# A change to a kernel

A Trainium2 kernel in Tile. Each change is traced through the code before it is run; then its result is given, and at the end why.

## The inputs

From the reference program:

~~~python
D_MODEL = 1024
BATCH = 1
SEQ = 512
DEPTH = 1
DEC_BATCH = 1
DEC_SEQ = 256
PAST_LEN = 128
N_META = 16
NORM_EPS = 1e-6
SSM_WIDTH = D_MODEL // 2
SSM_GROUP = 16
SSM_GROUPS = SSM_WIDTH // SSM_GROUP
SSM_STATE = 64
SSM_DT_MIN = 1e-3
SSM_DT_MAX = 1e-1
RET_HEADS = 4
RET_QK_DIM = 128
RET_V_DIM = 2 * RET_QK_DIM
RET_QK_WIDTH = RET_HEADS * RET_QK_DIM
RET_V_WIDTH = RET_HEADS * RET_V_DIM
RET_CHUNK = 128
ROPE_BASE = 10000.0
D_FF = ((-(-8 * D_MODEL // 3) + 255) // 256) * 256
IN_SPLITS = (SSM_WIDTH, RET_QK_WIDTH, RET_QK_WIDTH, RET_V_WIDTH, RET_V_WIDTH, D_MODEL, D_MODEL)
IN_WIDTH = sum(IN_SPLITS)
IN_SPLIT_POINTS = tuple(sum(IN_SPLITS[:i + 1]) for i in range(len(IN_SPLITS) - 1))
kernel_name = "hybrid_s5_retention_encoder"
_drawn_inputs = setup_inputs
def setup_inputs(seed: int = 0) -> dict:
    key = jax.random.key(seed)
    ks = jax.random.split(key, 24)
    f32 = jnp.float32
    def normal(k, shape):
        return jax.random.normal(k, shape, f32)
    def dense(k, fan_in, fan_out):
        return normal(k, (DEPTH, fan_in, fan_out)) * fan_in ** -0.5
    def gain(k, shape):
        return 1.0 + 0.02 * normal(k, shape)
    ssm_shape = (DEPTH, 2, SSM_GROUPS, SSM_STATE)
    b_shape = (DEPTH, 2, SSM_GROUPS, SSM_STATE, SSM_GROUP)
    c_shape = (DEPTH, 2, SSM_GROUPS, SSM_GROUP, SSM_STATE)
    n_idx = jnp.arange(SSM_STATE, dtype=f32)
    heads = jnp.arange(RET_HEADS, dtype=f32)
    decay_init = jnp.log(2.0 ** (5.0 + heads) - 1.0)
    return {
        "x_prompt": normal(ks[0], (BATCH, SEQ, D_MODEL)),
        "x_sample": normal(ks[1], (DEC_BATCH, DEC_SEQ, D_MODEL)),
        "meta_tokens": 0.5 * normal(ks[2], (N_META, D_MODEL)),
        "norm_mix_g": gain(ks[3], (DEPTH, D_MODEL)),
        "w_in": dense(ks[4], D_MODEL, IN_WIDTH),
        "ssm_lam_re": -0.5 + 0.01 * normal(ks[5], ssm_shape),
        "ssm_lam_im": jnp.pi * n_idx + 0.01 * normal(ks[6], ssm_shape),
        "ssm_log_step": jax.random.uniform(ks[7], (DEPTH, 2, SSM_GROUPS), f32,
                                           math.log(SSM_DT_MIN), math.log(SSM_DT_MAX)),
        "ssm_b_re": normal(ks[8], b_shape) * (2 * SSM_GROUP) ** -0.5,
        "ssm_b_im": normal(ks[9], b_shape) * (2 * SSM_GROUP) ** -0.5,
        "ssm_c_re": 0.5 * normal(ks[10], c_shape),
        "ssm_c_im": 0.5 * normal(ks[11], c_shape),
        "ssm_d": normal(ks[12], (DEPTH, SSM_WIDTH)),
        "w_ssm_glu": dense(ks[13], SSM_WIDTH, 2 * D_MODEL),
        "ret_decay_logit": decay_init + 0.01 * normal(ks[14], (DEPTH, 2, RET_HEADS)),
        "w_ret_out": dense(ks[15], RET_V_WIDTH, D_MODEL),
        "w_out": dense(ks[16], D_MODEL, D_MODEL),
        "norm_ffn_g": gain(ks[17], (DEPTH, D_MODEL)),
        "w_ffn_in": dense(ks[18], D_MODEL, 2 * D_FF),
        "w_ffn_out": dense(ks[19], D_FF, D_MODEL),
        "norm_final_g": gain(ks[20], (D_MODEL,)),
    }
def setup_inputs(seed=0):
    import zlib
    import numpy as np
    out = dict(_drawn_inputs(seed))
    spreads = {}
    factors = {'norm_mix_g': 3.965, 'ssm_lam_re': 8.0, 'norm_ffn_g': 4.087, 'norm_final_g': 2.958}
    for name, (base, spread) in spreads.items():
        noise = np.random.default_rng([zlib.crc32(name.encode()), seed]).standard_normal(out[name].shape)
        drawn = base * np.exp(spread * noise) if base else spread * noise
        out[name] = jnp.asarray(drawn.astype(out[name].dtype))
    for name, factor in factors.items():
        out[name] = (out[name] * factor).astype(out[name].dtype)
    return out
~~~

## The kernel

This version passes the check below. Parts that the changes do not touch are left out, as marked.

~~~python
import math
from collections import deque
import concourse.bass as bass
import concourse.tile as tile
from concourse import mybir
from concourse.masks import make_identity
F32 = mybir.dt.float32
F32R = mybir.dt.float32r
I32 = mybir.dt.int32
AF = mybir.ActivationFunctionType
ALU = mybir.AluOpType
PSUM = bass.MemoryType.PSUM
DRAM = bass.MemoryType.DRAM
D = 1024
NM = 16
SP = 512
SS = 256
NT = SP + SS
NA = NT + NM
KT = D // 128
H = 4
DV = 256
G = 32
DFF = 2816
KF = DFF // 128
EPS = 1e-6
MAGIC = 12582912.0
QSCALE = 128 ** -0.5
SPILL = 10
WR = 3
WH = 6
EARLY = (1, 2)
AH = 6
# ... lines 34 to 45 stand in the diff
SEQ = 'B Z0 A D KS VM F V0 KL QD F C F F V1 F V2 KT S2 F F KU ST QL KR F F O2 S1 VL F Z2 F QU S0 O1 QR F DL Z1 QS F O0 F ZL'
HALF = 3.84
E_T = (0, 0.794)
R_T = (13, 0.997)
D_T = (15, 0.629)
X_T = (45, 1.361)
S_T = (12, 5.4)
T_FREE = 82.607
C_DT = 2.446
Y_T = (73, 3.91)
N0 = 11
def build(nc, tc, I, O):
    V = nc.vector
    A = nc.scalar
    P = nc.gpsimd
    T = nc.tensor
    def pool(name, bufs=1, side=None, space=None):
        kw = {}
        if space is not None:
            kw["space"] = space
        if side is not None:
            kw["side"] = side
        if space is not DRAM:
            kw["reuse_waits"] = "tile"
        return tc.tile_pool(name=name, bufs=bufs, **kw)
    def raw(t):
        return t.bitcast(F32)
    def mm3(out, l, r, start, stop):
        T.matmul(out, l[0], r[0], start=start, stop=False)
        T.matmul(out, l[0], r[1], start=False, stop=False)
        T.matmul(out, l[1], r[0], start=False, stop=stop)
    def mm(out, l, r, start=True, stop=True):
        T.matmul(out, l, r, start=start, stop=stop)
    def tt(e, out, a, b, op):
        e.tensor_tensor(out=out, in0=a, in1=b, op=op)
    def ts(e, out, a, s1, op0, s2=None, op1=None):
        if op1 is None:
            e.tensor_scalar(out=out, in0=a, scalar1=s1, scalar2=None, op0=op0)
        else:
            e.tensor_scalar(out=out, in0=a, scalar1=s1, scalar2=s2, op0=op0, op1=op1)
    def stt(out, a, s, b, op0, op1):
        V.scalar_tensor_tensor(out=out, in0=a, scalar=s, in1=b, op0=op0, op1=op1)
    def act(out, a, f, **kw):
        A.activation(out=out, in_=a, func=f, **kw)
    C3, C4 = P, P
    MUL, ADD, SUB = ALU.mult, ALU.add, ALU.subtract
    ctx = []
    def enter(cm):
        p = cm.__enter__()
        ctx.append(cm)
        return p
    def leave(cm):
        ctx.remove(cm)
        cm.__exit__(None, None, None)
    dr = enter(pool("dr", space=DRAM))
    uscr = dr.tile([512, 8, 99], F32, name="uscr")
    yscr = dr.tile([512, 8, 97], F32, name="yscr")
    kdscr = dr.tile([G, 16, 15, 16], F32, name="kdscr")
    fbscr = dr.tile([G // 4, 128, 2, 4, 128], F32, name="fbscr")
    kqscr = dr.tile([2 * H, 128, NA], F32, name="kqscr")
    vscr = dr.tile([H, 128, 6, DV], F32, name="vscr")
    vmscr = dr.tile([H, 2 * NM, DV], F32, name="vmscr")
    zscr = dr.tile([H, 128, 6, DV], F32, name="zscr")
    tabscr = dr.tile([H, 128, 6, 256], F32, name="tabscr")
    gascr = dr.tile([KT, 128, NT], F32, name="gascr")
    gbscr = dr.tile([KT, 128, NT], F32, name="gbscr")
    pp_cm = pool("pp", bufs=2, space=PSUM)
    pp = enter(pp_cm)
    p1_cm = pool("p1", bufs=4, space=PSUM)
    p1 = enter(p1_cm)
    def pair():
        return pp.tile([128, 2, 512], F32, name="pair", tag="pair")
    def single():
        return p1.tile([128, 512], F32, name="single", tag="single")
    cp = enter(pool("cp"))
    ident = cp.tile([128, 128], F32, name="ident")
    make_identity(nc, ident)
    mhalf = cp.tile([128, 8], F32, name="mhalf")
    P.memset(mhalf, -0.5)
    zero8 = cp.tile([128, 8], F32, name="zero8")
# ... lines 126 to 129 left out
    def load(src, p=None):
# ... lines 131 to 134 left out
        nc.sync.dma_start(out=r, in_=src)
        return r
    def convert(x, eng=V, p=wk, bufs=WH, tag="w"):
        hi = p.tile([128, 512], F32R, name="whi", tag=tag + "hi", bufs=bufs)
        lo = p.tile([128, 512], F32R, name="wlo", tag=tag + "lo", bufs=bufs)
        act(hi, x, AF.Copy)
        tt(eng, lo, x, raw(hi), SUB)
        return hi, lo
    def whole(src, **kw):
        box = []
        def first():
            box.append(load(src))
            return convert(box[0][:, 0:512], **kw)
        return [first, lambda: convert(box[0][:, 512:1024], **kw)]
    class Ops:
        def __init__(self, src, ahead):
            self.src, self.q, self.ahead = src, deque(), ahead
        def fill(self, n):
            while len(self.q) < n:
                f = next(self.src, None)
# ... lines 155 to 188 left out
    def ret_unit(j):
        es = [(V, P)[b] for b in RS[(j - 44) // 2]]
# ... lines 191 to 193 left out
        def p1():
# ... lines 195 to 197 left out
            tt(es[0], a21, a21, a22, ADD)
            tt(es[1], a11, a21, a11, SUB)
            return w
        def p2():
            a11, a12, a21, a22 = pieces()
            w = convert(a12)
            tt(es[2], a12, a12, a11, SUB)
            return w
        def p6():
            a11, a12, a21, a22 = pieces()
            w = convert(a11)
            tt(es[3], a11, a22, a11, SUB)
# ... lines 210 to 284 left out
    def rstd_from(part, ss, p, n=1):
        r, v, y = (p.tile([128, n], F32, name=m, tag=f"{m}{n}", bufs=3) for m in ("rstd", "rvar", "rtmp"))
        if n == 1:
            ts(P, v, ss, 1.0 / D, MUL, part, ADD)
        else:
            ts(P, v, ss, 1.0 / D, MUL)
            tt(P, v, v, part, ADD)
# ... lines 292 to 305 left out
    n1 = [n1p.tile([128, KT, n], F32R, name=f"n1{s}") for s, n in (("hi", NA + NM), ("lo", NA))]
# ... lines 307 to 361 left out
    def s5_params():
# ... lines 363 to 365 left out
        V.tensor_copy(out=dt, in_=prm[:, 2, :])
# ... lines 367 to 375 left out
        def angle():
# ... lines 377 to 407 left out
            for _ in range(2):
# ... lines 409 to 427 left out
        def powers():
            for st, n in ((1, 1), (2, 2), (4, 4)):
                ts_ = [x0.tile([128, 4, G], F32, name="pq", tag="pq", bufs=4)[:, :n] for _ in range(4)]
# ... lines 431 to 433 left out
                for t, a, b in zip(ts_, (xr, xi, xr, xi), (ar, ai_, ai_, ar)):
                    tt(V, t, a, b, MUL)
                    yield
                tt(V, pw[:, 0, st + 1:st + 1 + n, :], ts_[0], ts_[1], SUB)
                yield
                tt(V, pw[:, 1, st + 1:st + 1 + n, :], ts_[2], ts_[3], ADD)
                yield
        bts = [x0.tile([128, G, 16], F32, name="bt", tag="bt", bufs=2) for _ in range(2)]
        def inputs():
            t1, t2, t3, t4, cr, ci, nr = (tmp() for _ in range(7))
            ai = pw[:, 1, 1, :]
            yield from chain(
                lambda: ts(V, nr, pw[:, 0, 1, :], -1.0, ADD),
                lambda: tt(V, t2, ai, li, MUL),
                lambda: tt(V, t3, ai, lr, MUL),
                lambda: tt(V, t1, nr, lr, MUL),
                lambda: tt(V, t4, nr, li, MUL),
                lambda: tt(V, t1, t1, t2, ADD),
                lambda: tt(V, t3, t3, t4, SUB),
                lambda: tt(V, cr, t1, den, MUL),
                lambda: tt(V, ci, t3, den, MUL))
# ... lines 455 to 489 left out
    xts = [x0.tile([128, D], F32, name="xt", tag="xt", bufs=7) for _ in range(7)]
    nxs = [x0.tile([128, D], F32, name="nx", tag="nx", bufs=7) for _ in range(7)]
    rows = [128] * 6 + [NM]
    def load_x(i):
        src = I["meta"]
        if i < 6:
            src = I["xp"][128 * i:128 * i + 128] if i < 4 else I["xs"][128 * (i - 4):128 * (i - 4) + 128]
        nc.sync.dma_start(out=xts[i][:rows[i]], in_=src)
# ... lines 498 to 538 left out
    def n1_hi(i):
        for hf, ps in enumerate(halves[i]):
            act(n1_part(i, hf)[0], ps, AF.Copy)
    def n1_lo(i):
        for hf, ps in enumerate(halves[i]):
            hi, lo = n1_part(i, hf)
            tt(V, lo, ps, raw(hi), SUB)
            if i == 6:
                tt(V, n1[0][:, hf * 4:hf * 4 + 4, NA:], ps, raw(hi), SUB)
# ... lines 548 to 555 left out
    def proj_block(ps, w, c0, width, kt=KT, act_src=n1, wofs=0, by_pass=False):
        if by_pass:
            for n, (i, j) in enumerate(((0, 0), (1, 0), (0, 1))):
# ... lines 559 to 567 left out
    def proj_fm(ps, w, meta=0, **kw):
# ... lines 569 to 587 left out
    def step(n):
        for _ in range(n):
# ... lines 590 to 667 left out
    def e_lane():
# ... lines 669 to 677 left out
        es = {0: gbank(0, pwE, 0, Bb, False)}
        ets = {}
        yield
        es[1] = gbank(1, pwE, 0, Bb, False)
        ets[0] = transposed(es[0])
# ... lines 683 to 685 left out
        for b in range(NB):
            if b + 2 < NB:
                es[b + 2] = gbank(b + 2, pwE, 0, Bb, False)
            if b + 1 < NB:
                ets[b + 1] = transposed(es.pop(b + 1))
# ... lines 691 to 706 left out
    def scan_lane():
        Xf = X.rearrange("p r g c -> p (r g) c")
        A8f = sc[:, 0:128].rearrange("p (k x) -> p k x", k=2)
        def step(dst, src, nseq, parts):
# ... lines 711 to 715 left out
            tt(V, pv, seqs(src)[:, :, None, :].to_broadcast(sh),
               A8f[:parts, None].to_broadcast(sh), MUL)
            d = seqs(dst)
            tt(V, d, d, pv[:, :, 0, :], ADD)
            dv = (X[:parts, :, :, dst:dst + 65 * (nseq - 1) + 1:65] if nseq > 1
                  else X[:parts, :, :, dst:dst + 1])
# ... lines 722 to 724 left out
        V.tensor_copy(out=X[0:64, :, :, 66:67], in_=X[0:64, :, :, 1:2])
# ... lines 726 to 771 left out
    def y_lane():
# ... lines 773 to 798 left out
        for _ in lanes["r"]:
# ... lines 800 to 836 left out
    def decay_params():
# ... lines 838 to 846 left out
        V.reciprocal(out=z, in_=z)
# ... lines 848 to 864 left out
        for j, (src, c) in enumerate(((lf, 1.0), (lf, -1.0), (lf, 255.0), (lb, 1.0), (lb, -1.0), (lb, 256.0))):
            ts(V, dcols[:, j, :], src, c, MUL)
# ... lines 867 to 899 left out
    B11, B21, T1, T2, B22, T3, T4 = range(7)
    nops = {B11: quarter(0, 0), B21: quarter(1, 0), B22: quarter(1, 1), T1: quarter(0, 1)}
    def rsum(out, op, c, eng):
        hi, lo = (raw(x[:, c]) for x in nops[op])
        tt(eng, out, hi, lo, ADD)
    def n1_split(op, c, x, eng=V):
        hi, lo = nops[op]
        act(hi[:, c], x, AF.Copy)
        tt(eng, lo[:, c], x, raw(hi[:, c]), SUB)
    def sums_lane():
        for c in range(4):
            x, y = (tc_.tile([128, 384], F32, name=n, tag=n) for n in ("sx", "sy"))
            rsum(y, T1, c, P)
            rsum(x, B22, c, P)
            tt(P, x, x, y, SUB)
            rsum(y, B11, c, P)
            yield
            n1_split(T3, c, x)
            tt(P, y, y, x, ADD)
            hi, lo = (raw(t[:, c]) for t in nops[B21])
            tt(P, x, hi, y, SUB)
            tt(P, x, x, lo, ADD)
            yield
            n1_split(T2, c, y)
            n1_split(T4, c, x)
# ... lines 925 to 942 left out
    def run_event(name):
        nonlocal tn1, tc_
        if name == "free":
            for n in "es":
                for _ in lanes[n]:
# ... lines 948 to 952 left out
            for op in (T4, T3, T2):
                nops[op] = [tn1.tile([128, 4, 384], F32R, name=f"n1t{op}{x}") for x in ("hi", "lo")]
# ... lines 955 to 964 left out
    def small(name, bufs=1):
        return gp.tile([128, 384], F32, name=name, tag=name, bufs=bufs)
# ... lines 967 to 969 left out
    def product(op, ops, kt=4, onto=None):
        w = ws.next()
        ps = bank()[:, :384] if onto is None else onto
        for k in range(kt):
            l, r = [x[:, k * 128:(k + 1) * 128] for x in w], [x[:, k, :] for x in ops[op]]
            if onto is None:
                mm3(ps, l, r, k == 0, k == kt - 1)
            else:
                mm3_onto(ps, l, r)
        return ps
    def gate_pair(i, done):
        def prod(op):
            return product(op, nops)
        q1, u1, u2 = small("q1"), small("u1"), small("u2")
        act(q1, prod(B11), AF.Copy)
        yield
        c11 = small("c", NC)
        tt(V, c11, prod(B21), q1, ADD)
        done(i, 0, 0, c11)
        yield
        tt(V, u1, prod(T2), q1, ADD)
        yield
        c12 = small("c", NC)
        tt(V, c12, prod(B22), u1, ADD)
        yield
        tt(V, u2, prod(T3), u1, ADD)
        yield
        c21 = small("c", NC)
        tt(V, c21, prod(T4), u2, ADD)
        done(i, 1, 0, c21)
        yield
        c22 = small("c", NC)
        p5 = prod(T1)
        tt(V, c12, p5, c12, ADD)
        done(i, 0, 1, c12)
        tt(V, c22, p5, u2, ADD)
# ... lines 1006 to 1013 left out
    st = [dict() for _ in range(H)]
    def hilo(name, shape, src, eng=V, p=None):
        p = p or hp
        hi = p.tile(shape, F32R, name=name + "hi", tag=name + "hi")
        lo = p.tile(shape, F32R, name=name + "lo", tag=name + "lo")
        act(hi, src, AF.Copy)
        tt(eng, lo, src, raw(hi), SUB)
        return hi, lo
# ... lines 1022 to 1091 left out
    def v_split(h, i):
# ... lines 1093 to 1097 left out
        tt(P if i in VLP else V, vlo, st[h]["vr", i], raw(vhi), SUB)
# ... lines 1099 to 1102 left out
        ps = bank()
# ... lines 1104 to 1106 left out
        ps = bank()
# ... lines 1108 to 1121 left out
        ps = bank()
# ... lines 1123 to 1131 left out
        ps = bank()
# ... lines 1133 to 1165 left out
    def f(n=1):
        for _ in range(n):
            next(filler, None)
    t1s = {}
    def t1_sum(c, eng):
        x = small(("q1", "u1", "u2")[c]) if c < 3 else hp.tile([128, 512], F32, name="sr", tag="sr", bufs=1)[:, :384]
        b1 = hp.tile([128, 2, DV], F32, name="zo", tag="zo", bufs=1).rearrange("p a b -> p (a b)")[:, :384]
        rsum(x, T1, c, eng)
        rsum(b1, B11, c, eng)
# ... lines 1175 to 1223 left out
        ps = pair()
# ... lines 1225 to 1255 left out
    def v_last(h):
        w = []
        pre = b_steps()
        for g in ((0, 1), (2, 3), (4, 5, 6)):
            ps = [bank() for _ in g]
# ... lines 1261 to 1268 left out
            for p, j in zip(ps, g):
                n = 128 if j < 6 else 2 * NM
                s = small("c", NC)[:n, :DV]
                act(s, p[:n, :DV], AF.Copy)
                nc.sync.dma_start(out=vscr[h][:, j] if j < 6 else vmscr[h], in_=s)
        for _ in pre:
            pass
    def plain_units():
        for i in range(2 * H):
            yield from kq_unit(i)
        for h in range(H - 1):
            yield from v_unit(h)
    next(lanes["e"])
    u_out(0)
    u_block(1, 1)
    u_out(1)
    u_block(2, 1)
    u_out(2)
    u_block(3, 0)
    ws.fill(2)
    next(lanes["e"])
    u_block(3, 1)
    fetch(6)
    u_out(3)
    nc.sync.dma_start(out=dlg, in_=I["dlg"].to_broadcast([128, 8]))
    nc.sync.dma_start(out=midx, in_=I["midx"])
    nc.sync.dma_start(out=rel, in_=I["rel"])
    nc.sync.dma_start(out=jrow, in_=I["jrow"])
    ws.ahead = WH - 2
    passed(0)
    for t in plain_units():
        passed(t)
    passed(1000)
    for g in lanes.values():
        for _ in g:
            pass
    b_start()
    v_last(H - 1)
    ws.ahead = 4
    def z_load(h):
        if h < H:
            z = g2.tile([128, 6, DV], F32, name="z", tag="z", bufs=2)
            nc.sync.dma_start(out=z, in_=zscr[h])
            zs[h] = z
    zs = {}
    g2 = None
    def z_start():
        nonlocal g2
        leave(cms["ha"])
        cms["g2"] = pool("g2", side="right")
        g2 = enter(cms["g2"])
        z_load(0)
        z_load(1)
    def t1_split(h, c):
        if h == 0:
            n1_split(T1, c, t1s[c])
    for h in range(H):
        calls = {
            "KS": lambda: k_split(h), "VM": lambda: vm_split(h), "Z0": lambda: z_out(h - 1, 0) if h else 0,
            "V0": lambda: v_split(h, 0), "KT": lambda: k_states(h), "QD": lambda: q_decay(h),
            "V1": lambda: v_split(h, 1), "V2": lambda: v_split(h, 2), "KL": lambda: k_load(h + 1),
            "S2": lambda: scores(h, 2), "VL": lambda: (vm_load(h + 1), v_load(h + 1, 0)),
            "ST": lambda: states(h), "KU": lambda: k_turn(h + 1), "KR": lambda: k_rope(h + 1),
            "O2": lambda: outs(h, 2), "S1": lambda: scores(h, 1), "QL": lambda: q_load(h + 1),
            "Z2": lambda: z_out(h, 2), "O1": lambda: outs(h, 1), "S0": lambda: scores(h, 0),
            "QU": lambda: q_turn(h + 1), "Z1": lambda: z_out(h, 1), "DL": lambda: dm_load(h + 1),
            "QR": lambda: q_rope(h + 1), "O0": lambda: outs(h, 0), "QS": lambda: q_split(h + 1), "F": f, "ZL": lambda: z_start() if h == H - 1 else 0,
            "A": lambda: t1_split(h, 0), "B": lambda: t1_split(h, 1), "C": lambda: t1_split(h, 2),
            "D": lambda: t1_split(h, 3),
        }
        for name in SEQ.split():
            calls[name]()
    z_out(H - 1, 0)
    f(100)
    leave(cms["hp"])
    zt_cm = pool("ztp")
    ztp = enter(zt_cm)
    def operand(p, op):
        return [p.tile([128, 4, 384], F32R, name=f"z{op}{x}") for x in ("hi", "lo")]
    zops = {op: operand(ztp, op) for op in (B11, B21, B22, T1)}
    def z_features(h, r, c, sg):
        yield
        yield
# ... lines 1352 to 1372 stand in the diff
        tt(eng, lo, x, raw(hi), SUB)
    todo = []
    def g_done(h, r, c, x):
        s = g2.tile([128, 384], F32, name="gs", tag="gs", bufs=4)
        act(s, x, AF.Sigmoid)
        tt((V, P)[DE[h][2 * r + c]], s, x, s, MUL)
        todo.append(z_features(h, r, c, s))
    def forward():
        for t in list(todo):
            if next(t, todo) is todo:
                todo.remove(t)
# ... lines 1384 to 1389 stand in the diff
        for _ in gate_pair(h, g_done):
            forward()
    first = {}
    for op in (B11, T1):
        for m in range(2):
            first[m, op] = product(op, zops)
            forward()
    while todo:
        forward()
    leave(cms["g2"])
    leave(cms["gp"])
    leave(cms["tn"])
    leave(n1p_cm)
    zt2_cm = pool("zt2")
    zt2 = enter(zt2_cm)
    gl_cm = pool("glp", side="right")
    glp = enter(gl_cm)
    zops.update({op: operand(zt2, op) for op in (T2, T3, T4)})
    yT = [glp.tile([128, 4, NT], F32R, name=f"yT{x}") for x in ("hi", "lo")]
    def slot(name="sgb"):
# ... lines 1410 to 1423 stand in the diff
    sgbs = []
    def sgb_load(m):
        t = slot()
        nc.sync.dma_start(out=t, in_=gbscr[m].rearrange("p (b c) -> p b c", b=2))
        sgbs.append(t)
# ... lines 1429 to 1461 stand in the diff
        nc.sync.dma_start(out=yr, in_=yscr[128 * m:128 * m + 128])
        return yr
    def y_split(m, yr):
        for lo_, hi_, c0 in ((0, SP, 0), (SP, NT, 65)):
            n = (hi_ - lo_) // 8
            oh = yT[0][:, m, lo_:hi_].rearrange("p (c t) -> p t c", t=8)
            ol = yT[1][:, m, lo_:hi_].rearrange("p (c t) -> p t c", t=8)
            act(oh, yr[:, :, c0:c0 + n], AF.Copy)
            tt(V, ol, yr[:, :, c0:c0 + n], raw(oh), SUB)
# ... lines 1471 to 1483 stand in the diff
    for i in range(10):
        if i < len(plan):
            plan[i]()
        next(rp[i % 2])
    yrs = [y_load(0), y_load(1)]
    for m in range(4, KT):
        sgb_load(m)
    for i in range(2, 4):
        for j, _ in enumerate(ret_pair(i)):
            if j in (2, 4):
                m = 2 * i - 4 + (j > 2)
                y_split(m, yrs[m])
                if m + 2 < 4:
                    yrs.append(y_load(m + 2))
    man.__exit__(None, None, None)
    leave(zt2_cm)
    leave(zr_cm)
    leave(zt_cm)
    wx_cm = pool("wx")
    wx = enter(wx_cm)
    we_cm = pool("we")
    we = enter(we_cm)
    mx_cms = [pool(n) for n in ("mxp2", "mxp1")]
    mxps = [enter(c) for c in mx_cms]
    mx2 = [mxps[0].tile([128, KT, 384], F32R, name=f"mx2{s}") for s in ("hi", "lo")]
    mx1 = [mxps[1].tile([128, KT, 384], F32R, name=f"mx1{s}") for s in ("hi", "lo")]
    def glu_block(w, wofs):
        ps = [bank()[:, :384] for _ in range(2)]
        for b in range(2):
            proj_block(ps[b], w, 384 * b, 384, kt=4, act_src=yT, wofs=wofs)
        return ps
    for m in range(KT):
        sga = glp.tile([128, 2, 384], F32, name="sga", tag="yr", bufs=2)
        nc.sync.dma_start(out=sga, in_=gascr[m].rearrange("p (b c) -> p b c", b=2))
        w = ws.two()
        psg = glu_block(w, 512)
        sg = [small(n) for n in ("q1", "q5")]
        for b in range(2):
            act(sg[b], psg[b], AF.Sigmoid)
            tt(P, sg[b], sg[b], sga[:, b], MUL)
        psv = glu_block(w, 0)
        for b, mxh in enumerate((mx1, mx2)):
            tt(V, sg[b], psv[b], sg[b], MUL)
            tt(P, sg[b], sg[b], sgbs[m][:, b], ADD)
            act(mxh[0][:, m], sg[b], AF.Copy)
            tt(V, mxh[1][:, m], sg[b], raw(mxh[0][:, m]), SUB)
    leave(gl_cm)
    leave(w4_cm)
    hp2 = enter(pool("hp2", side="right"))
    hres = hp2.tile([128, 6, D], F32, name="hres")
    gffn = hp2.tile([128, D], F32, name="gffn")
    for i in range(6):
        nc.sync.dma_start(out=hres[:, i], in_=I["xp"][128 * i:128 * i + 128] if i < 4
                          else I["xs"][128 * (i - 4):128 * (i - 4) + 128])
    nc.sync.dma_start(out=gffn, in_=I["gffn"].to_broadcast([128, D]))
    n2pa_cm = pool("n2pa", side="right")
    n2pa = enter(n2pa_cm)
    B11, B21, T1, T2, B22, T3, T4 = range(7)
    n2 = [[n2pa.tile([128, 4, 384], F32R, name=f"n2{op}{s}") for s in ("hi", "lo")] for op in range(2)]
    boxes = {}
    def fetch2(m):
        if m < KF and m not in boxes:
            boxes[m] = load(I["wfi"][2 * m]), load(I["wfi"][2 * m + 1], fp if m % 2 else None)
    def ffn_early(m):
        box = []
        def p1():
            box.append(load(I["wfi"][2 * m]))
            return convert(box[0][:, 0:512])
        return [p1, lambda: convert(box[0][:, 512:1024])]
    def ffn_unit(m):
        def pieces():
            g, u = boxes[m]
            return g[:, 0:512], g[:, 512:1024], u[:, 0:512], u[:, 512:1024]
        def s1():
            a11, a12, a21, a22 = pieces()
            tt(P, a21, a21, a22, ADD)
        def s2():
            a11, a12, a21, a22 = pieces()
            tt(P, a11, a21, a11, SUB)
        def p1():
# ... lines 1564 to 1613 left out
    accs = [bank() for _ in range(6)]
# ... lines 1615 to 1621 left out
    wos = [ws.next() for _ in range(KT)]
# ... lines 1623 to 1629 left out
        ps = []
# ... lines 1631 to 1637 left out
    def rows_first(ps, j, mid):
        b1 = wx.tile([128, 4, 128], F32, name="b1", tag="b1", bufs=3)
        for op in (B11, B21):
            hi, lo = at(op, j)
            act(hi, ps[op], AF.Copy)
            tt(V, lo, ps[op], raw(hi), SUB)
# ... lines 1644 to 1646 left out
    def rows_second(ps, j, nx, mid):
        b1 = keep[j]
        h21, l21 = (raw(x) for x in at(B21, j))
        hi = {op: at(op, j)[0] for op in (T1, T2, B22, T3, T4)}
        lo = {op: at(op, j)[1] for op in (T1, T2, B22, T3, T4)}
        x1, x2 = (nx[:, c:c + 512].rearrange("p (q c) -> p q c", q=4) for c in (0, 512))
        x3, x4 = (wx.tile([128, 4, 128], F32, name="xc", tag="xc", bufs=2) for _ in range(2))
        def low(e, op, x):
            tt(e, lo[op], x, raw(hi[op]), SUB)
        tt(V, x1, ps[0], b1, SUB)
        act(hi[T1], x1, AF.Copy)
# ... lines 1658 to 1660 left out
        act(hi[T2], x2, AF.Copy)
        tt(P, x4, x4, l21, ADD)
        low(V, T1, x1)
        tt(V, x3, ps[1], b1, SUB)
        act(hi[B22], ps[1], AF.Copy)
        mid()
        tt(V, lo[B22], ps[1], raw(hi[B22]), SUB)
        low(V, T2, x2)
        act(hi[T3], x3, AF.Copy)
        act(hi[T4], x4, AF.Copy)
        low(P, T3, x3)
        low(V, T4, x4)
# ... lines 1673 to 1676 left out
        ps = bank()
# ... lines 1678 to 1693 left out
    for i in range(6):
        if i == 3:
# ... lines 1696 to 1698 left out
            n2 += [[n2pb.tile([128, 4, 384], F32R, name=f"n2{op}{s}") for s in ("hi", "lo")]
                   for op in range(2, 7)]
        ps = col_half(i)
# ... lines 1702 to 1717 left out
    pre = {(m, op): product(op, n2) for m in EARLY for op in (B11, B21)}
# ... lines 1719 to 1721 left out
    for op in (B11, B21):
        pre[0, op] = product(op, n2)
# ... lines 1724 to 1729 left out
    def small(name, bufs=1):
        return f1.tile([128, 384], F32, name=name, tag=name, bufs=bufs)
    early = {}
    for m in (0,) + EARLY:
        q1, c11 = small("q1", 3), small("c11", 3)
        act(q1, pre[m, B11], AF.Copy)
        tt(V, c11, pre[m, B21], q1, ADD)
        early[m] = pre[m, B11], c11
# ... lines 1738 to 1749 left out
    ffscr = dr.tile([SPILL, 128, NT], F32, name="ffscr")
    def prod(op, onto=None):
        return product(op, n2, onto=onto)
    def gate(c11):
        sA = small("sA")
# ... lines 1755 to 1757 left out
    def pair_sum(ps, q1):
        c11 = small("c11", 3)
        tt(V, c11, ps, q1, ADD)
        return c11
    def gated(m, fr):
        q5, u2, c12, sB = (small(n) for n in ("q5", "u2", "c12", "sB"))
        if m in early:
            u, c11 = early[m]
            y = prod(T1)
            act(q5, y, AF.Copy)
            yield
            sA = gate(c11)
        else:
            u = prod(B11)
            q1 = small("q1", 3)
            act(q1, u, AF.Copy)
            yield
            sA = gate(pair_sum(prod(B21), q1))
            y = prod(T1)
            act(q5, y, AF.Copy)
        prod(T2, u)
        act(u2, u, AF.Copy)
        prod(B22, y)
        tt(V, c12, y, u2, ADD)
        act(sB, c12, AF.Sigmoid)
        tt(V, sB, c12, sB, MUL)
        prod(T3, u)
        tt(V, q5, u, q5, ADD)
        tt(V, fr[:, 384:], q5, sB, MUL)
        yield
        prod(T4, u)
        tt(V, fr[:, 0:384], u, sA, MUL)
        if m == 3:
            nc.sync.dma_start(out=gfin, in_=I["gfin"].to_broadcast([128, D]))
        if m % 2:
            fa = ffs[m - 1]
            tt(P, fa[:, 384:], fa[:, 384:], fr[:, 384:], ADD)
            if m < SPILL:
                for j, x in ((m - 1, fa), (m, fr)):
                    nc.sync.dma_start(out=ffscr[j], in_=x)
                    ffs[j] = None
        yield
    def gated_last(get, fr):
        q1 = small("q1", 3)
        q5, u2, c12, sB = (small(n) for n in ("q5", "u2", "c12", "sB"))
        act(q1, get(B11), AF.Copy)
        sA = gate(pair_sum(get(B21), q1))
        yield
        act(q5, get(T1), AF.Copy)
        tt(V, u2, get(T2), q1, ADD)
        tt(P, c12, u2, q5, ADD)
        yield
        tt(V, c12, get(B22), c12, ADD)
        act(sB, c12, AF.Sigmoid)
        tt(P, sB, c12, sB, MUL)
        yield
        tt(V, u2, get(T3), u2, ADD)
        tt(P, q5, u2, q5, ADD)
        tt(P, fr[:, 384:], q5, sB, MUL)
        yield
        tt(V, u2, get(T4), u2, ADD)
        tt(V, fr[:, 0:384], u2, sA, MUL)
    before = None
    for m in range(KF):
# ... lines 1822 to 1825 left out
        g = gated(m, fr)
# ... lines 1827 to 1830 left out
        before = g
    done = [prod(B11)]
# ... lines 1833 to 1850 left out
    def halves_of(a, w, stage):
# ... lines 1852 to 1860 left out
        def rest():
            alo = f2r.tile([128, 384], F32R, name="alo", tag="alo", bufs=AH)
            wlo = wk.tile([128, 512], F32R, name="wlo", tag="wlo", bufs=WH)
            tt(V, alo, a, raw(ahi), SUB)
            tt(V, wlo, x, raw(whi), SUB)
            return (ahi, alo), (whi, wlo)
        return rest
    class Pair:
# ... lines 1869 to 1872 left out
        def load(self, hf):
            src = I["wfo"][hf, self.p]
            if hf:
                t = w21()
            elif self.j < WR:
                return load(src)
            else:
                t = f2r.tile([128, 1024], F32, name="w20", tag="w20", bufs=3)
            nc.sync.dma_start(out=t, in_=src)
# ... lines 1882 to 1923 left out
    def f2src():
# ... lines 1925 to 1930 left out
        for _ in range(7 * len(order)):
            yield one
    def f2items():
        for n, g in enumerate(groups):
            prs = [Pair(p, j, False) for j, p in enumerate(g)]
            for op in range(7):
# ... lines 1937 to 1941 left out
                for j, p in enumerate(prs):
# ... lines 1943 to 1947 left out
    for _ in tail:
# ... lines 1949 to 1961 left out
    def rows_out(i, q, yo):
        dst = O["yp"][128 * i:128 * i + 128] if i < 4 else O["ys"][128 * (i - 4):128 * (i - 4) + 128]
        nc.sync.dma_start(out=dst[:, 512 * q:512 * q + 512], in_=yo)
# ... lines 1965 to 2004 left out
    for g in groups:
        last = g is groups[-1]
        banks_of = {}
        for op in range(6 if last else 7):
# ... lines 2009 to 2012 left out
            for k in range(len(g)):
# ... lines 2014 to 2021 left out
                for _ in range(min(len(late), 3)):
# ... lines 2023 to 2033 left out
    ks = [ops.next() for _ in g]
    while late:
        late.popleft()()
    for i in range(3):
        ps = banks_of["u"][i]
        for k, w in enumerate(ks):
# ... lines 2040 to 2055 left out
    yo = [row_tile() for _ in range(2)]
# ... lines 2057 to 2133 left out
def kernel(**inputs):
# ... lines 2135 to 2139 left out
    outs = {
        "yp": nc.dram_tensor("out_yp", (SP, D), F32, kind="ExternalOutput").ap(),
        "ys": nc.dram_tensor("out_ys", (SS, D), F32, kind="ExternalOutput").ap(),
# ... lines 2143 to 2147 left out
~~~

## The check

Each version is built for the chip and then run in the instruction-level simulator with its race detector on. The run must end, and the outputs must be finite and agree with the reference within bounds. A version can fail by a data race, a semaphore race, a deadlock, NaN or inf, wrong values, a read of memory that it has not written, or a refusal by the build. The simulator fills memory that was never written with NaN and refuses most reads of bytes that still belong to an earlier tile. Tile gives a tile its slot at its first write; tiles of one tag take their slots in the order in which the code first writes them, while other ready work may be reordered; a deadlock over slots is found when the kernel is built.

## Change 1, to the kernel above

~~~diff
--- before.py
+++ after.py
@@ -34,12 +34,11 @@
 WARM = 24
 NPLAIN = 20
 NC = 3
-PV = ((1, 0, 1, 1), (0, 0, 0, 0), (0, 0, 1, 0), (0, 1, 1, 1))
+PV = ((1, 0, 1, 0), (0, 0, 0, 0), (0, 1, 0, 1))
 ZR = (0, 1, 0, 1)
 PL = {3: (1, 1, 0, 0), 5: (1, 1, 0, 0), 6: (0, 0, 0, 0)}
-PLAN = (2, 0, 3, 0, 1, 1)
+PLAN = (2, 1, 1, 1)
 GE = ((1, 1, 0, 1), (1, 1, 1, 1), (1, 1, 1, 1), (1, 0, 1, 1))
-CE = ((1, 0), (1, 1), (1, 0), (1, 1))
 RS = ((1, 1, 1, 0), (1, 1, 1, 1), (1, 1, 0, 1), (1, 1, 1, 1))
 DE = ((1, 1, 1, 1), (1, 1, 0, 1), (1, 1, 1, 1), (1, 1, 0, 1))
 VLP = (0, 1, 2)
@@ -1352,21 +1351,18 @@
         ps = bank()[:, :384]
         for i in range(3):
             T.transpose(ps[:, i * 128:i * 128 + 128], zs[h][:, 3 * c + i, r * 128:(r + 1) * 128], ident)
-        x = sg
-        tt(V, x, ps, x, MUL)
-        yield
         k = 2 * (h % 2) + r
-        if h < 2 and c:
-            for t in zops[B11]:
-                tt(V, x, x, raw(t[:, k]), SUB)
-            yield
-        z_split((T1 if c else B11) if h < 2 else (B22 if c else B21), k, x)
-        yield
-        if h >= 2 and c:
-            hi, lo = zops[T1]
-            e = P if ZR[k] else V
-            tt(e, zr[k], x, raw(hi[:, k]), SUB)
-            tt(e, zr[k], zr[k], raw(lo[:, k]), SUB)
+        op = (T1 if c else B11) if h < 2 else (B22 if c else B21)
+        x = sg if op == B22 else zx[op][k]
+        tt(V, x, ps, sg, MUL)
+        yield
+        if op == T1:
+            tt(V, x, x, zx[B11][k], SUB)
+            yield
+        z_split(op, k, x)
+        yield
+        if op == B22:
+            tt(P if ZR[k] else V, zr[k], x, zx[T1][k], SUB)
     def z_split(op, k, x, eng=V):
         hi, lo = (t[:, k] for t in zops[op])
         act(hi, x, AF.Copy)
@@ -1384,6 +1380,7 @@
     zr_cm = pool("zr")
     zrp = enter(zr_cm)
     zr = [zrp.tile([128, 384], F32, name=f"zr{i}") for i in range(4)]
+    zx = {op: [zrp.tile([128, 384], F32, name=f"zx{op}{i}") for i in range(4)] for op in (B11, T1, B21)}
     for h in range(H):
         if h:
             z_load(h + 1)
@@ -1410,14 +1407,9 @@
         return glp.tile([128, 2, 384], F32, name=name, tag="sgb", bufs=8)
     def small(name):
         return glp.tile([128, 384], F32, name=name, tag=name, bufs=2)
-    zy = [t[:, c] for t in (slot("zy"), slot("zy")) for c in range(2)]
-    def z_less(dst, src, op, part, sign, es):
+    def z_less(dst, a, b, es):
         for c in range(4):
-            t = raw(zops[op][part][:, c])
-            if sign < 0:
-                tt(es[c], dst[c], t, src[c], SUB)
-            else:
-                tt(es[c], dst[c], src[c], t, ADD if sign else SUB)
+            tt((V, P)[es[c]], dst[c], a[c], b[c], SUB)
     def z_splits(op, src):
         for c in range(4):
             z_split(op, c, src[c], P if PL[op][c] else V)
@@ -1429,33 +1421,37 @@
     def gated(m, c, x):
         tt((V, P)[GE[m // 2][2 * (m % 2) + c]], sgbs[m][:, c], x, sgbs[m][:, c], MUL)
     def ret_pair(i, ps=None):
-        q1, q5, u, c12 = (small(n) for n in ("q1", "q5", "u", "c12"))
+        q1, q5, u2, c12 = (small(n) for n in ("q1", "q5", "u", "c12"))
         if ps:
-            act(q1, ps[0], AF.Copy)
-            act(q5, ps[1], AF.Copy)
+            u, y = ps
+            act(q1, u, AF.Copy)
+            act(q5, y, AF.Copy)
             yield
         else:
-            act(q1, product(B11, zops), AF.Copy)
+            u = product(B11, zops)
+            act(q1, u, AF.Copy)
             yield
         c = small("c")
         tt(V, c, product(B21, zops), q1, ADD)
         gated(2 * i, 0, c)
         yield
         if not ps:
-            act(q5, product(T1, zops), AF.Copy)
-            yield
-        tt(V, c12, product(B22, zops), q5, ADD)
-        yield
-        tt(V, u, product(T2, zops), q1, ADD)
-        tt((V, P)[CE[i][0]], c12, c12, u, ADD)
+            y = product(T1, zops)
+            act(q5, y, AF.Copy)
+            yield
+        product(B22, zops, onto=y)
+        yield
+        product(T2, zops, onto=u)
+        act(u2, u, AF.Copy)
+        tt(V, c12, y, u2, ADD)
         gated(2 * i, 1, c12)
         yield
-        tt(V, u, product(T3, zops), u, ADD)
-        tt((V, P)[CE[i][1]], q5, q5, u, ADD)
+        product(T3, zops, onto=u)
+        tt(V, q5, u, q5, ADD)
         gated(2 * i + 1, 1, q5)
         yield
-        tt(V, u, product(T4, zops), u, ADD)
-        gated(2 * i + 1, 0, u)
+        product(T4, zops, onto=u)
+        tt(V, sgbs[2 * i + 1][:, 0], u, sgbs[2 * i + 1][:, 0], MUL)
         yield
     def y_load(m):
         yr = glp.tile([128, 8, 97], F32, name="yr", tag="yr", bufs=2)
@@ -1471,13 +1467,12 @@
     for m in range(4):
         sgb_load(m)
     rp = [ret_pair(m, (first[m, B11], first[m, T1])) for m in range(2)]
+    t3, t4 = zx[B11], zx[B21]
     stages = [lambda: z_splits(T2, zr),
-              lambda: z_less(zy, zr, B11, 0, 0, [(V, P)[b] for b in PV[0]]),
-              lambda: z_less(zy, zy, B11, 1, 0, [(V, P)[b] for b in PV[1]]),
-              lambda: z_splits(T3, zy),
-              lambda: z_less(zr, zr, B21, 0, -1, [(V, P)[b] for b in PV[2]]),
-              lambda: z_less(zr, zr, B21, 1, 1, [(V, P)[b] for b in PV[3]]),
-              lambda: z_splits(T4, zr)]
+              lambda: z_less(t3, zr, t3, PV[0]),
+              lambda: z_splits(T3, t3),
+              lambda: z_less(t4, t4, zr, PV[2]),
+              lambda: z_splits(T4, t4)]
     plan = [lambda n=n: [stages.pop(0)() for _ in range(n)] for n in PLAN]
     for r in rp:
         next(r)
~~~

### Trace

1. The diff, hunk by hunk.
 - Constants: `PV` drops to three rows, `PLAN` becomes `(2, 1, 1, 1)`, and `CE` goes.
 - `z_features`: the product goes into new fp32 tiles `zx[op][k]` (into `sg` for B22). T1 subtracts `zx[B11][k]`, and `zr[k]` is formed from `zx[T1][k]`.
 - Pool `zr`: twelve more tiles `zx` of [128, 384] F32.
 - `zy` (two slots of tag `sgb`) goes, and `z_less` takes fp32 operands.
 - `ret_pair`: PSUM tiles `u` and `y` stay open, and T2, T3, T4 and B22 accumulate through `product(..., onto=...)`.
 - `stages`: seven become five, with `t3, t4 = zx[B11], zx[B21]`.

2. Keys and first writes of `zx`. For h<2, op is B11 (c=0) or T1 (c=1). For h>=2 it is B21 or B22. Only B22 lacks a key, and `x = sg if op == B22 else zx[op][k]` covers that. k = 2*(h%2)+r runs 0..3, so each of the twelve tiles is written once. The closure sees `zx` because it is assigned before `for h in range(H)` creates any feature.

3. Is `zx[B11][k]` written before T1 reads it? `gate_pair` calls `done(i, 0, 0)`, `done(i, 1, 0)`, then `done(i, 0, 1)`; the (1, 1) call is left out, and it can follow only once c22 exists. B11 writes x in its third step, while T1 subtracts in its fourth step and joined `todo` later. The traced order is therefore write then read, and Tile builds the dependency from it. `zx[T1][k]`, written in h=0 or 1, is read at h+2, with a whole head between.

4. Algebra. Old T1 was x-hi-lo of B11, and new T1 is x-B11. Old zr was B22-T1, and the new one is the same. T3: old zr-B11, new `z_less(t3, zr, t3)` = zr-B11. T4: old B21hi-zr+B21lo, new `t4 - zr` with t4=B21. In-place outputs coincide exactly with an input. `zx[B11]` is overwritten after its last reader (T1), and `zx[B21]` has no other reader after its split. The values agree.

5. `PLAN` against the products. The four entries sum to 5, the number of stages. i=0: T2 split and t3, then rp[0] B21. i=1: T3 split, rp[1] B21. i=2: t4, rp[0] B22. i=3: T4 split, rp[1] B22. i=4 and 5: T2. i=6 and 7: T3. i=8 and 9: T4. Each operand is split before its product. `PV[0]` and `PV[2]` exist. With one earlier `next`, each generator makes six yields, as the code has. The order of `ws.next()` is unchanged, since each yield holds the same product.

6. `ret_pair` sums. u=B11, y=T1, with q1 and q5 copied first. y+=B22; u+=T2; u2=u; c12=y+u2 = T1+B22+B11+T2. u+=T3; q5=u+q5. u+=T4. The old code formed the same four sums. The copies of u precede the later matmul in code, so write-after-read edges hold.

7. Operand rules. `tt(V, c12, y, u2, ADD)`, `tt(V, q5, u, q5, ADD)` and the last `tt(V, sgbs..., u, ...)` each have one PSUM input on VectorE, within the Trainium skill's PSUM limit of one. The old `gated(2 * i + 1, 0, u)` could have chosen P, which cannot read PSUM; the new line names V. The GpSimd forms in `z_less` and `zr[k]` are SBUF only.

8. Accumulation bits. `mm3` starts with `start=True` over all 384 columns of u, which sets their bits. A later start in the same bank would clear them, but the bank belongs to u's tile until T4's reader. The body of `mm3_onto` is left out; `gated` in the FFN part uses it for the same pattern.

9. Banks. u0, u1, y0 and y1 are now held through i=8 and 9, and each B21 wants one more bank. The pools hold eight. The body of `bank()` is left out. `accs = [bank() for _ in range(6)]` shows at least six can be taken. If `bank()` had no slot left for B21 beside the four, the build would find a slot deadlock. That remains open and undecidable here.

10. Space in the gate loop, bytes per partition. `zr` is entered before `for h in range(H)`; `g2`, `gp`, `tn` and `n1p` are left only after it.
 - n1: 8*800*4 + 8*784*4 = 50688.
 - T2, T3, T4 of `tn1`: 6*6144 = 36864.
 - `ztp`: four operands, 8*6144 = 49152.
 - zr: 4*1536 = 6144.
 - g2: z 2*6144 + gs 4*1536 = 18432.
 - gp: q1, u1, u2 and three c = 9216.
 - whi and wlo, `bufs=WH`=6: 12*2048 = 24576.
 - Sum 195072 before the change, with no weight load tile counted.

11. `zx` adds 12*1536 = 18432, giving 213504. `ident`, `mhalf` and `zero8` add 576, giving 214080. At least one [128, 1024] load tile, as `box[0][:, 512:1024]` needs, adds 4096: 218176. The Trainium skill's SBUF page gives 224 KiB active and about 208 KiB (212992) usable after the DMA-descriptor scratch. The floor is over by 5184 bytes. Before the change, 195648 plus four loads (16384) is 212032, which fits under the same limit.

12. Does freed space pay for it? `zy` gave back nothing: tag `sgb` keeps `bufs=8`, and it belongs to `glp`, opened later. `CE` is only a constant. No pool in step 10 shrinks.

13. The ret phase: ztp 49152 + zr 24576 + zt2 36864 + glp (yT 24576, sgb 24576, five smalls 15360, yr 6208) + converted weights 24576 = 205888. `ident` and the 8-wide tiles make 206464, and two loads 214656, again over 212992. How many load tiles exist is left out, and so is whether `kernel` shrinks the scratch (lines 2135 to 2139). With the full 229376 bytes both phases could fit.

14. Weighing. Arithmetic, order and operand rules hold. The twelve `zx` tiles are the riskiest addition: the printed tiles alone pass the usable SBUF in the gate loop, on every schedule, at build. The bank question of step 9 is only possible. The forecast is a build refusal for lack of space, with doubt because the builder's exact limit is not printed.

Verdict before the run: the build refuses it (chance of passing: 40 in 100).

### Result

The version was refused by the build.

~~~text
ValueError: Not enough space for pool "zr" with 24 kb per partition, max_allocated=0 in MemoryType.SB. There was 6.59375 kb per partition left
  Pool allocated at kernel.py:93
  line 2140, in kernel: build(nc, tc, ins, outs)
  line 2058, in build: leave(ctx[-1])
  line 98, in leave: cm.__exit__(None, None, None)
~~~

## Trying a fix

Steps 10 and 11 found this fault. The message's 24 kb for pool "zr" is four `zr` plus twelve `zx` tiles of 1.5 kb. The 6.59375 kb left holds only the four, so the `zx` values need homes elsewhere.

~~~diff
--- before.py
+++ after.py
@@ -1354,14 +1354,17 @@
         k = 2 * (h % 2) + r
         op = (T1 if c else B11) if h < 2 else (B22 if c else B21)
-        x = sg if op == B22 else zx[op][k]
+        x = zr[k] if op == B11 else sg
         tt(V, x, ps, sg, MUL)
         yield
         if op == T1:
-            tt(V, x, x, zx[B11][k], SUB)
+            tt(V, zr[k], x, zr[k], SUB)
+            x = zr[k]
             yield
         z_split(op, k, x)
+        if op in (B11, B21):
+            nc.sync.dma_start(out=zxscr[op][:, k], in_=x)
         yield
         if op == B22:
-            tt(P if ZR[k] else V, zr[k], x, zx[T1][k], SUB)
+            tt(P if ZR[k] else V, zr[k], x, zr[k], SUB)
     def z_split(op, k, x, eng=V):
         hi, lo = (t[:, k] for t in zops[op])
@@ -1381,5 +1384,5 @@
     zrp = enter(zr_cm)
     zr = [zrp.tile([128, 384], F32, name=f"zr{i}") for i in range(4)]
-    zx = {op: [zrp.tile([128, 384], F32, name=f"zx{op}{i}") for i in range(4)] for op in (B11, T1, B21)}
+    zxscr = dr.tile([2, 128, 4, 384], F32, name="zxscr")
     for h in range(H):
         if h:
@@ -1468,5 +1471,9 @@
         sgb_load(m)
     rp = [ret_pair(m, (first[m, B11], first[m, T1])) for m in range(2)]
-    t3, t4 = zx[B11], zx[B21]
+    zb = [slot("zb") for _ in range(4)]
+    for j, t in enumerate(zb):
+        k = 2 * (j % 2)
+        nc.sync.dma_start(out=t, in_=zxscr[j // 2][:, k:k + 2])
+    t3, t4 = ([t[:, c] for t in zb[n:n + 2] for c in range(2)] for n in (0, 2))
     stages = [lambda: z_splits(T2, zr),
               lambda: z_less(t3, zr, t3, PV[0]),
~~~

Pool `zr` returns to 6 kb, inside the reported 6.59375 kb. Each `zr[k]` holds B11, then T1, then B22 - T1; B11 and B21 wait in DRAM. Four `sgb` slots are free until `sgb_load(4)`, so `glp` keeps its size. B11's split and store precede the overwrite by T1 in code. The risks are the DRAM round trip and the PSUM banks held open by `ret_pair`: four, plus two brief B21 products, against eight. Chance of passing: 82 in 100.

The patched version passed the check.

The run confirms that both phases build, and that the values agree after the trip through DRAM; the patched version was not run on a chip. The patch cures the fault for the check, since pool `zr` is back to four tiles. It gives up copies that stay in SBUF: T1's subtraction into `zr[k]` now waits for B11's split and store. The hunks were not tested one by one.

## Why change 1 failed

The message states the rule that decides the case: a pool must fit whole in what the pools open beside it leave. Before the change, `zr` needed 4 × 384 × 4 = 6144 bytes per partition, with 608 bytes over. That margin was all that kept the gate loop within SBUF, and the change falls 17824 bytes short.

On a chip. The build refuses this version, so no program exists and nothing reaches a chip.

The trace in hindsight. The forecast was right. Steps 10 and 11 decided it: the pools add up to 195072 bytes, plus 18432. The floor of 5184 over is well below the true shortfall of 17824, a difference of 12640 bytes that the printed code does not account for: tiles that the count left out, perhaps three further load tiles (12288), or a limit other than 212992.

Step 2 is false where it says "each of the twelve tiles is written once". Each is written twice: T1 by its subtraction, B11 and B21 again by `z_less`. Step 9 is false where it holds y0 and y1 "through i=8 and 9": the last reader of `y` is `tt(V, c12, y, u2, ADD)`, at i=4 and 5, and only u0 and u1 stay open to the end. All four are still held while each B21 product asks for its bank.

The first result answers step 13 for the gate phase alone: whatever scratch `kernel` leaves, the pools did not fit. It does not show what the limit is. The failing version's own ret phase was not reached as a separate refusal, and the patched version has another layout there. Step 9 rested on the left-out `bank()`; the patched version keeps the same `ret_pair` and built, so no slot deadlock was there. Step 11 relied on an unprinted number of load tiles.

To carry over. When a change keeps extra fp32 tiles in a pool opened while the large operand pools are still open, add up bytes per partition of everything live at that point, and compare the pool's growth with the space left.
